# A change to a kernel

A Trainium2 kernel in raw Bass. Each change is traced through the code before it is run; then its result is given, and at the end why.

## The inputs

From the reference program:

~~~python
D_MODEL = 1024
BATCH = 1
SEQ = 256
DEPTH = 2
GRID_W = 64
CTX_LEN = 256
N_MIXERS = 2
N_HYENA = (DEPTH + N_MIXERS - 1) // N_MIXERS
N_MLSTM = DEPTH // N_MIXERS
N_SUB = 3
N_MOD = 3 * N_SUB
D_FF = 2816
NORM_EPS = 1e-6
POS_BASE = 10000.0
HY_ORDER = 2
HY_SHORT = 3
HY_EMB = 33
HY_BANDS = (HY_EMB - 1) // 2
HY_FILT_HIDDEN = 64
HY_DECAY_SLOW = -math.log(1e-2) / 1.5
HY_DECAY_FAST = -math.log(1e-2) / 0.3
ML_INNER = 2 * D_MODEL
ML_HEADS = 4
ML_HEAD_DIM = ML_INNER // ML_HEADS
ML_QKV_BLOCK = 4
ML_CONV = 3
ML_CHUNK = 64
ML_NORM_EPS = 1e-5
ML_FGATE_BIAS_LO = 3.0
ML_FGATE_BIAS_HI = 6.0
kernel_name = 'hyena_mlstm_macaron_dit'
~~~

The reference program's inputs, by name, type and shape:

~~~text
x: float32 [1, 256, 1024]
c: float32 [1, 1024]
ctx: float32 [1, 256, 1024]
c_ctx: float32 [1024]
ada_w: float32 [2, 1024, 9216]
ada_b: float32 [2, 9216]
norm_g: float32 [2, 3, 1024]
final_g: float32 [1024]
ffn_w_in: float32 [2, 2, 1024, 5632]
ffn_w_out: float32 [2, 2, 2816, 1024]
hy_w_in: float32 [1, 1024, 3072]
hy_b_in: float32 [1, 3072]
hy_conv_w: float32 [1, 3, 3072]
hy_conv_b: float32 [1, 3072]
hy_f_w1: float32 [1, 33, 64]
hy_f_b1: float32 [1, 64]
hy_f_w2: float32 [1, 64, 64]
hy_f_b2: float32 [1, 64]
hy_f_w3: float32 [1, 64, 4096]
hy_f_b3: float32 [1, 4096]
hy_f_freq: float32 [1, 2, 64]
hy_log_decay: float32 [1, 2, 2, 1024]
hy_skip: float32 [1, 2, 1024]
hy_w_out: float32 [1, 1024, 1024]
hy_b_out: float32 [1, 1024]
ml_w_up: float32 [1, 1024, 4096]
ml_conv_w: float32 [1, 3, 2048]
ml_conv_b: float32 [1, 2048]
ml_w_q: float32 [1, 512, 4, 4]
ml_w_k: float32 [1, 512, 4, 4]
ml_w_v: float32 [1, 512, 4, 4]
ml_w_gate: float32 [1, 6144, 16]
ml_b_gate: float32 [1, 16]
ml_norm_g: float32 [1, 2048]
ml_skip: float32 [1, 2048]
ml_w_down: float32 [1, 2048, 1024]
~~~

## The kernel

This version passes the check below. Parts that the changes do not touch are left out, as marked.

~~~python
import math
from contextlib import ExitStack
import numpy as np
import concourse.bass as bass
from concourse import mybir
F32 = mybir.dt.float32
F32R = mybir.dt.float32r
ALU = mybir.AluOpType
ACT = mybir.ActivationFunctionType
P = 128
D = 1024
KT = D // P
# ... lines 13 to 33 left out
ALLC, LATC = slice(0, TOK), slice(CTX, TOK)
# ... lines 35 to 38 left out
def column_places():
    at, n = {}, 0
# ... lines 41 to 45 left out
        at[name] = n
        n += k
    return at, n
def build(nc, dram):
    at, n_vec = column_places()
    with ExitStack() as ctx:
# ... lines 52 to 57 left out
        def over(name, shape, offset, dt=F32):
            return nc.alloc_sbuf_tensor_at(name, shape, dt, offset=offset)
        def sem(name):
            return ctx.enter_context(nc.semaphore(name))
        h = fixed("h", [P, KT, TOK])
        act_at = place[0]
# ... lines 64 to 72 left out
        scr_at = place[0]
        scratch = fixed("scratch", [P, 24, TOK])
        tmp_at = place[0]
# ... lines 76 to 78 left out
        vec = fixed("vec", [P, n_vec])
# ... lines 80 to 83 left out
        ident = fixed("ident", [P, P])
        ones = fixed("ones", [P, P])
        cols4 = fixed("cols4", [P, 2, 4])
        cond_pad = fixed("cond_pad", [P, KT, 32])
        rnorm = fixed("rnorm", [P, 2, KT])
        assert place[0] <= nc.sbuf_usable_end, place[0] - nc.sbuf_usable_end
        def col(name, i=0, n=1):
            return vec[:, at[name] + i:at[name] + i + n]
        hidden = scratch
        silu_g = over("silu_g", [P, 2, TOK], tmp_at)
        ada_part = over("ada_part", [P, 512], tmp_at + 4096)
        cond_bc = over("cond_bc", [P, 2, D], ada_at)
        ada_w = over("ada_w", [P, 2, D], ada_at + 8192)
        ada_prod = over("ada_prod", [P, D], scr_at + FT * TOK * 4)
        nrm = scr_at + 32768
        tn = over("tn", [P, 4, TOK], nrm)
        sq = over("sq", [P, 2, TOK], nrm + 8192)
        diag = over("diag", [P, 4, P], nrm + 12288)
        sq_sum = over("sq_sum", [P, TOK], nrm + 14336)
# ... lines 103 to 109 stand in the diff
        fk = over("fk", [P, 2, 2, 512], act_at + 4096)
        hsq = over("hsq", [P, 3, 2, TOK], act_at + 12288)
        fsq = over("fsq", [P, 2, 2, 512], act_at + 24576)
        fsmall = over("fsmall", [P, 384], tmp_at)
        ada_in = [ada_raw[:, 0], ada_raw[:, 1], over("ada_in2", [P, 4, 512], w_hi_at + 4 * BLK)[:],
                  over("ada_in3", [P, 4, 512], kst_at + 16384)[:], over("ada_in4", [P, 4, 512], kst_at + 24576)[:]]
# ... lines 116 to 128 stand in the diff
        v_tok = over("v_tok", [P, 4, INNER], kst_at)
        score = over("score", [P, HEADS, 2, TOK], scr_at)
        xs = over("xs", [P, IT, LAT], scr_at + 16384)
        xc_head = over("xc_head", [P, HT, TOK], scr_at + 32768)
        q_head = over("q_head", [P, HT, LAT], scr_at + 40960)
        xc = over("xc", [P, 2, TOK], scr_at + 45056)
        bd = over("bd", [P, 2, HT, 3, P], ada_at)
        zs = over("zs", [P, IT, LAT], scr_at + 32768)
        row_i = over("row_i", [P, 2, TOK], tmp_at)
# ... lines 138 to 153 left out
        ps = ctx.enter_context(nc.psum_tensor("ps", [P, 8, 512], F32))
        s_const, s_tok, s_pos = sem("const_loaded"), sem("tokens_loaded"), sem("pos_loaded")
        s_mlp, s_fdft = sem("mlp_loaded"), sem("filter_dft_loaded")
        s_w3 = [sem(f"w3_loaded{u}") for u in range(4)]
        s_decay = [sem(f"decay_loaded{u}") for u in range(4)]
        s_dft, s_bdt, s_mask, s_out = sem("dft_loaded"), sem("gate_w_loaded"), sem("mask_loaded"), sem("out_stored")
        w_loaded = [sem("w_loaded0"), sem("w_loaded1")]
        w_hi_done, w_lo_done, w_used = sem("w_hi_done"), sem("w_lo_done"), sem("w_used")
        ada_loaded = [sem(f"ada_loaded{s}") for s in range(5)]
        ada_used, ada_evac, ada_cols, ada_mods = sem("ada_used"), sem("ada_evac"), sem("ada_cols"), sem("ada_mods")
        cond_zero, cond_ready = sem("cond_zero"), sem("cond_ready")
        cond_loaded, cond_rows = sem("cond_rows_loaded"), sem("cond_rows_ready")
        adaw_loaded = [sem("adaw_loaded0"), sem("adaw_loaded1")]
        adaw_used, scales_ready, gates_ready = sem("adaw_used"), sem("scales_ready"), sem("gates_ready")
        h_ready, sq_ready, ss_done, std_ready = sem("h_ready"), sem("sq_ready"), sem("ss_done"), sem("std_ready")
        rstd_ready, diag_ready, rb_ready = sem("rstd_ready"), sem("diag_ready"), sem("rb_ready")
        tn_ready, uhi_ready, u_ready = sem("tn_ready"), sem("uhi_ready"), sem("u_ready")
        sq_added, in_free = sem("sq_added"), sem("in_free")
        coef_a_ready, coef_g_ready = sem("coef_a_ready"), sem("coef_g_ready")
        silu_done, mul_done = sem("silu_done"), sem("mul_done")
        in_hi, in_lo, y_done = sem("in_hi"), sem("in_lo"), sem("y_done")
        f_pe, f_act, f_dve = sem("filter_pe"), sem("filter_act"), sem("filter_dve")
        pad_zero, pad_ready, conv_step = sem("pad_zero"), sem("pad_ready"), sem("conv_step")
# ... lines 177 to 182 stand in the diff
        m_done, m_evac, q_done, q_evac = sem("m_done"), sem("m_evac"), sem("q_done"), sem("q_evac")
        v_done, v_evac, gates_out = sem("v_done"), sem("v_evac"), sem("gates_out")
        sc_done, sc_evac, z_evac = sem("sc_done"), sem("sc_evac"), sem("z_evac")
        sel_done, row_act, row_dve = sem("sel_done"), sem("row_act"), sem("row_dve")
        rcol_done, rcol_ready, bc_done, a_dve, a_exp = (
            sem("rcol_done"), sem("rcol_ready"), sem("bc_done"), sem("a_dve"), sem("a_exp"))
        pt_done, pt_evac, pv_done, pv_evac, stat_done = (
            sem("pt_done"), sem("pt_evac"), sem("pv_done"), sem("pv_evac"), sem("stat_done"))
        hn_norm = sem("hn_norm")
        hn_std, hn_ready, hnt_done, ym_step, ym_ready = (
            sem("hn_std"), sem("hn_ready"), sem("hnt_done"), sem("ym_step"), sem("ym_ready"))
        out_ready = sem("out_ready")
# ... lines 195 to 199 left out
            return 6 if n else 4
        def inv_bank(st):
            return 0 if st == 7 else 4
        ROW = {s: i + 1 for i, s in enumerate(
            ("zero", "gsum0", "gsum1", "i0", "f0", "i1", "f1", "abs", "lf", "cum0", "cum1", "cum2", "cum3", "g",
# ... lines 205 to 225 stand in the diff
        @block.sync
        def _(sp):
            def load_w(g, i=0):
                if g >= 2:
                    sp.wait_ge(w_lo_done, g - 1 + 2 * i)
# ... lines 231 to 238 left out
            sp.dma_start(vec[:], dram["vec"]).then_inc(s_mlp, 16)
            def filter_unit(u):
                if u >= 2:
                    sp.wait_ge(f_pe, PE_F[f"taps{u - 2}_1"])
                    sp.wait_ge(f_act, ACT_F[f"window{u - 2}"])
                sp.dma_start(w3aug[0:FILT + 1, u % 2], dram["w3aug"][u]).then_inc(s_w3[u], 16)
                sp.dma_start(edecay[:, u % 2].rearrange("p d c -> p (d c)"),
# ... lines 246 to 257 stand in the diff
            load_pairs(2, 22)
            load_w(46)
            sp.wait_ge(w_used, G_HYOUT)
            sp.dma_start(dft_h[:], dram["dft_f"]).then_inc(s_dft, 16)
            sp.dma_start(dft_i[:], dram["dft_i"]).then_inc(s_dft, 16)
            load_w(47)
            load_w(48)
            sp.wait_ge(pw_done, 8)
# ... lines 266 to 291 left out
        def _(pool):
# ... lines 293 to 298 left out
            pool.dma_start(cond_bc[:].rearrange("p c k -> p (c k)"),
                           dram["cond_rows"].to_broadcast([P, 2 * D])).then_inc(cond_loaded, 16)
# ... lines 301 to 310 left out
            for it in range(8):
                hd, jt = it // 2, it % 2
                pool.wait_ge(sc_evac, hd + 1)
                pool.tensor_tensor(score_b[:, hd, jt], score[:, hd, jt, LATC], mask[:, 1, jt], ALU.mult).then_inc(masked, 1)
                pool.wait_ge(masked, 2 * it + 1)
                pool.tensor_tensor(score[:, hd, jt, LATC], score[:, hd, jt, LATC], mask[:, 0, jt],
                                   ALU.mult).then_inc(masked, 1)
        @block.scalar
        def _(act):
# ... lines 320 to 338 left out
            def affine(n, cols):
# ... lines 340 to 343 left out
                for k in range(KT):
                    act.wait_ge(tn_ready, 8 * n + k + 1)
                    for c, cd in SEQS:
                        if c.start >= cols.start:
                            last = act.activation(act_hi[:, k, c], tn[:, k % 4, c], ACT.Identity,
# ... lines 349 to 365 left out
            def out_proj(o, cols, src, first_ready):
                g0, nb = OUT_BLOCKS[o], OUT_N[o]
                def split_in(b, i=0):
                    if b < 2:
                        first_ready(act, b)
                    else:
                        act.wait_ge(w_used, g0 + b - 1 + 2 * i)
                        if o == 1:
                            act.wait_ge(z_done, 8)
# ... lines 375 to 377 left out
                    act.activation(act_hi[:, s:s + 2, cols], src(b, i), ACT.Copy).then_inc(in_hi, 1)
# ... lines 379 to 382 left out
                def first():
# ... lines 384 to 398 left out
            def sine(stage):
                act.wait_ge(f_dve, DVE_F[f"arg{stage}_6"])
                act.activation(fmlp[0:FILT, 2 + stage, :], fmlp[0:FILT, 0, :], ACT.Sin).then_inc(f_act, 1)
            def windows(u):
                act.wait_ge(s_decay[u], 16)
                e = edecay[:, u % 2]
                act.activation(e, e, ACT.Exp).then_inc(f_act, 1)
                act.wait_ge(f_act, ACT_F[f"decay{u}"])
                if u > 0:
                    act.wait_ge(f_dve, DVE_F[f"taps{u - 1}"])
                for dr in range(2):
                    for t in range(2):
                        last = act.activation(window[:, dr, t], e[:, dr], ACT.Exp, scale=col("neg_t", t))
                last.then_inc(f_act, 1)
            def tap_squares(u):
                act.wait_ge(f_dve, DVE_F[f"taps{u}"])
                if u > 0:
                    act.wait_ge(f_pe, PE_F[f"sums{u - 1}"])
                act.activation(fsq[:], fk[:], ACT.Square).then_inc(f_act, 1)
            def token_squares(b):
                act.wait_ge(h_ready, 2 * b + 2)
# ... lines 420 to 454 stand in the diff
                first, rest = out_proj(n, cols, hidden_tiles(cols), lambda e, b: e.wait_ge(in_free, 2 * f + b + 1))
                ffn_in(f, cols, first)
                rest()
# ... lines 458 to 464 stand in the diff
            act.wait_ge(cond_loaded, 16)
            act.activation(cond_bc[:], cond_bc[:], ACT.Silu).then_inc(cond_rows, 1)
            ffn(0, 0, ALLC)
            affine(1, ALLC)
            split_w(G_HYIN + 1)
            def hy_in(j, i=0):
                for t in range(2):
# ... lines 472 to 478 left out
                    act.activation(pad[:, t, :, 1:257],
                                   ps[:, 2 * (j % 2) + t, :].rearrange("p (s n) -> p s n", s=2), ACT.Identity,
                                   bias=vec[:, bass.ds(at["hy_b_in"] + tile + 4 * i, 1)]).then_inc(pad_ready, 1)
                split_w(G_HYIN + j + 2, i)
            hy_in(0)
            hy_in(1)
            with act.Fori(0, 5) as i:
                hy_in(2, i)
                hy_in(3, i)
# ... lines 488 to 499 stand in the diff
            rest()
            squares(2, ALLC)
            affine(2, ALLC)
            split_w(G_FFN[1] + 1)
# ... lines 504 to 509 left out
            for j in range(8):
                for t in range(2):
# ... lines 512 to 518 left out
                    act.activation(pad[:, t, :, 1:257],
                                   ps[:, 2 * (j % 2) + t, :].rearrange("p (s n) -> p s n", s=2),
                                   ACT.Copy).then_inc(xm_ready, 1)
                if j % 2 == 0:
                    act.wait_ge(m_done, j // 2 + 1)
                    act.activation(bd[:, j // 2 % 2, :, 0, :], ps[:, 6, :].rearrange("p (a c) -> p a c", a=HT),
                                   ACT.Copy).then_inc(m_evac, 1)
# ... lines 526 to 532 left out
                for t in range(2):
                    tile = 2 * j + t
                    act.wait_ge(q_done, tile + 1)
                    act.activation(q_head[:, tile % HT, :], ps[:, 4 + t, 0:LAT], ACT.Copy).then_inc(q_evac, 1)
                for t in range(2):
                    tile = 2 * j + t
                    act.wait_ge(v_done, tile + 1)
                    act.activation(v_tok[:, :, tile * P:tile * P + P],
                                   ps[:, 6, :].rearrange("p (a c) -> p a c", a=4), ACT.Copy).then_inc(v_evac, 1)
                if j == 7:
# ... lines 543 to 545 left out
                    for g in (2, 3):
                        act.activation(gsum[32 * g:32 * g + 16, :], ps[32 * g:32 * g + 16, 7, :],
                                       ACT.Copy).then_inc(gates_out, 1)
                if j % 2:
                    act.wait_ge(sc_done, j // 2 + 1)
                    act.activation(score[:, j // 2], ps[:, 4:6, :], ACT.Copy, scale=DH ** -0.5).then_inc(sc_evac, 1)
# ... lines 552 to 621 left out
            first, rest = out_proj(4, LATC, lambda b, i: ym[:, bass.ds(2 * b + 4 * i, 2), :],
# ... lines 623 to 631 left out
        def _(dve):
# ... lines 633 to 638 left out
            def ada_copy(q):
                dve.wait_ge(ada_used, 2 * q + 2)
                if not isinstance(q, int) or q > 0:
                    dve.wait_ge(ada_cols, q)
                dve.tensor_copy(ada_part[:], ps[:, 4, :]).then_inc(ada_evac, 1)
# ... lines 644 to 690 left out
            def scaled(n, cols, final=False):
# ... lines 692 to 695 left out
                def lo(k):
# ... lines 697 to 699 left out
                    for c, cd in SEQS:
                        if c.start >= cols.start:
                            last = dve.scalar_tensor_tensor(act_lo[:, k, c], tn[:, k % 4, c],
# ... lines 703 to 705 left out
                for k in range(KT):
# ... lines 707 to 712 left out
                    for c, cd in SEQS:
                        if c.start >= cols.start:
                            last = dve.scalar_tensor_tensor(tn[:, k % 4, c], h[:, k, c], coef_a[:, n, k, cd:cd + 1],
# ... lines 716 to 727 left out
            def ffn_in(f, cols, first_out, c0=0, n_ada=0):
# ... lines 729 to 749 left out
                first = max(inner, 1)
# ... lines 751 to 754 left out
            def out_proj(o, cols):
# ... lines 756 to 771 left out
                def first():
                    split_in(0, src)
                    split_in(1, src)
                def rest(c0=None):
# ... lines 776 to 791 left out
                    for m in range(KT):
                        dve.wait_ge(y_done, 8 * o + m + 1)
                        for c, cd in SEQS:
                            if c.start >= cols.start:
                                last = dve.scalar_tensor_tensor(h[:, m, c], ps[:, m, c], coef_g[:, o, m, cd:cd + 1],
                                                                h[:, m, c], ALU.mult, ALU.add)
                        last.then_inc(h_ready, 1)
# ... lines 799 to 802 left out
            def ffn(f, n, cols, c0=0, n_ada=0):
                first, rest = out_proj(n, cols)
# ... lines 805 to 809 left out
            dve.memset(fmlp[FILT:FILT + 1, 3, :], 1.0).then_inc(f_dve, 1)
# ... lines 811 to 818 left out
            for stage in range(2):
                n = DVE_F[f"arg{stage}_0"] - 1
                dve.wait_ge(f_pe, PE_F[f"mlp{stage}"])
                bias = col("f_b1" if stage == 0 else "f_b2")[0:FILT]
                dve.tensor_scalar(X, ps[0:FILT, 2, 0:256], bias, col("f_freq", stage)[0:FILT],
                                  ALU.add, ALU.mult).then_inc(f_dve, 1)
                dve.wait_ge(f_dve, n + 1)
                dve.tensor_scalar(N, X, 1.0 / two_pi, magic, ALU.mult, ALU.add).then_inc(f_dve, 1)
                dve.wait_ge(f_dve, n + 2)
                dve.tensor_scalar(N, N, magic, None, ALU.subtract).then_inc(f_dve, 1)
                dve.wait_ge(f_dve, n + 3)
                dve.scalar_tensor_tensor(X, N, -c1, X, ALU.mult, ALU.add).then_inc(f_dve, 1)
                dve.wait_ge(f_dve, n + 4)
                dve.scalar_tensor_tensor(X, N, -c2, X, ALU.mult, ALU.add).then_inc(f_dve, 1)
                dve.wait_ge(f_dve, n + 5)
                dve.scalar_tensor_tensor(X, N, -c3, X, ALU.mult, ALU.add).then_inc(f_dve, 1)
                dve.wait_ge(f_dve, n + 6)
                dve.tensor_scalar(X, X, pi32, -pi32, ALU.min, ALU.max).then_inc(f_dve, 1)
            def taps(u):
                dve.wait_ge(f_act, ACT_F[f"window{u}"])
                if u > 0:
                    dve.wait_ge(f_act, ACT_F[f"squares{u - 1}"])
                for t in range(2):
                    dve.wait_ge(f_pe, PE_F[f"taps{u}_{t}"])
                    dve.tensor_tensor(fk[:, 0, t], ps[:, 2 * t, :], window[:, 0, t], ALU.mult)
                    last = dve.scalar_tensor_tensor(fk[:, 1, t], ps[:, 2 * t + 1, :], col("tap_mask", t),
                                                    window[:, 1, t], ALU.mult, ALU.mult)
                last.then_inc(f_dve, 1)
# ... lines 847 to 855 stand in the diff
                dve.wait_ge(f_dve, DVE_F[f"half{u}"])
                dve.tensor_tensor(fsq[:, 0, 0], fsq[:, 0, 0], fsq[:, 0, 1], ALU.add).then_inc(f_dve, 1)
            def add_token_squares(b):
                dve.wait_ge(f_act, ACT_F[f"hsq{b}"])
                if b > 1:
                    dve.wait_ge(f_dve, DVE_F[f"hadd{b - 2}"])
                dve.tensor_tensor(hsq[:, 0], hsq[:, 0], hsq[:, (0, 1, 2, 1)[b]], ALU.add).then_inc(f_dve, 1)
            taps(0)
            sum_diff(0)
            ada_copy(0)
# ... lines 866 to 881 stand in the diff
            add_token_squares(3)
            dve.wait_ge(f_dve, DVE_F["hadd2"])
            dve.tensor_tensor(sq_sum[:], hsq[:, 0, 0], hsq[:, 0, 1], ALU.add).then_inc(f_dve, 1)
# ... lines 885 to 890 stand in the diff
            rms_diag(0, ALLC)
# ... lines 892 to 901 stand in the diff
            dve.memset(pad[:], 0.0).then_inc(pad_zero, 1)
            def conv(dst, t, w0, wn, b0, tile, i, per, step_sem):
                def c(first):
                    return vec[:, bass.ds(first + tile + per * i, 1)]
                n = 3 * tile + 3 * per * i
                dve.tensor_scalar(dst, pad[:, t, :, 1:257], c(w0 + wn), c(b0), ALU.mult, ALU.add).then_inc(step_sem, 1)
                dve.wait_ge(step_sem, n + 1)
                dve.scalar_tensor_tensor(dst, pad[:, t, :, 0:256], c(w0), dst, ALU.mult, ALU.add).then_inc(step_sem, 1)
                dve.wait_ge(step_sem, n + 2)
                dve.scalar_tensor_tensor(dst, pad[:, t, :, 2:258], c(w0 + 2 * wn), dst,
                                         ALU.mult, ALU.add).then_inc(step_sem, 1)
            def hy_in(j, i=0):
                for t in range(2):
                    tile = 2 * j + t
                    dve.wait_ge(pad_ready, tile + 1 + 4 * i)
                    dst = hyp[:, bass.ds(tile + 4 * i, 1), :].rearrange("p a (s n) -> p (a s) n", s=2)
                    conv(dst, t, at["hy_conv_w"], 24, at["hy_conv_b"], tile, i, 4, conv_step)
                split_w(G_HYIN + j + 2, i)
            steps = [0]
# ... lines 921 to 927 stand in the diff
            own(dve.tensor_tensor(gb[:], coef_g[:, 1], b_out, ALU.mult))
            dve.wait_ge(hy_step, steps[0])
            for m in range(KT):
                for c, cd in SEQS:
                    ins = dve.tensor_scalar(h[:, m, c], h[:, m, c], gb[:, m, cd:cd + 1], None, ALU.add)
            own(ins)
            hy_in(1)
            with dve.Fori(0, 5) as i:
# ... lines 936 to 941 stand in the diff
                zr, zi, kr, ki = z[:, 0:2], z[:, 2:4], k[:, 0:2], k[:, 2:4]
                if st > 0:
                    dve.wait_ge(pw_done, st)
                if st > 1:
                    dve.wait_ge(z_done, st - 1)
                dve.wait_ge(fwd_evac, st + 1)
                dve.tensor_tensor(pwa[:], zi, ki, ALU.mult)
                own(dve.tensor_tensor(pwb[:], zr, ki, ALU.mult))
                dve.wait_ge(hy_step, steps[0])
                own(dve.tensor_tensor(zr, zr, kr, ALU.mult))
                own(dve.tensor_tensor(zi, zi, kr, ALU.mult))
                dve.wait_ge(hy_step, steps[0] - 1)
                dve.tensor_tensor(zr, zr, pwa[:], ALU.subtract)
                dve.wait_ge(hy_step, steps[0])
                dve.tensor_tensor(zi, zi, pwb[:], ALU.add).then_inc(pw_done, 1)
            def gate(st):
# ... lines 958 to 980 stand in the diff
            first, rest = out_proj(1, ALLC)
            first()
            gate(7)
            rest()
# ... lines 985 to 990 left out
            for kind in range(3):
                w = w4[:, kind].rearrange("p t (j a) -> p t j a", a=1).to_broadcast([P, IT, 4, 16])
                ins = dve.tensor_tensor(wg4[:, kind], wg4[:, kind], w, ALU.mult)
            ins.then_inc(comb_step, 1)
            dve.wait_ge(comb_step, 1)
            for kind in range(3):
                ins = dve.tensor_tensor(wg4[:, kind, :, 0:2], wg4[:, kind, :, 0:2], wg4[:, kind, :, 2:4], ALU.add)
            ins.then_inc(comb_step, 1)
            dve.wait_ge(comb_step, 2)
            for kind in range(3):
                ins = dve.tensor_tensor(wg4[:, kind, :, 0], wg4[:, kind, :, 0], wg4[:, kind, :, 1], ALU.add)
            ins.then_inc(comb_step, 1)
# ... lines 1003 to 1010 left out
            for j in range(8):
# ... lines 1012 to 1019 left out
                for t in range(2):
                    tile = 2 * j + t
                    dve.wait_ge(xc_ready, tile + 1)
                    dve.tensor_scalar(xs[:, tile, :], xc_head[:, tile % HT, LATC], col("ml_skip", tile), None,
                                      ALU.mult).then_inc(xs_done, 1)
# ... lines 1025 to 1033 left out
            for dr in range(2):
                dve.tensor_scalar(row_i[R, dr], ps[R, 4 + 2 * dr, :], col("b_gate", 2 * dr)[R], None,
                                  ALU.add).then_inc(row_dve, 1)
                dve.tensor_scalar(row_f[R, dr], ps[R, 5 + 2 * dr, :], col("b_gate", 2 * dr + 1)[R], None,
                                  ALU.add).then_inc(row_dve, 1)
# ... lines 1039 to 1132 left out
            first, rest = out_proj(4, LATC)
# ... lines 1134 to 1142 left out
        def _(pe):
# ... lines 1144 to 1153 left out
            def in_block(g, i, bank, cols, norm_n=None, frees=False):
# ... lines 1155 to 1158 left out
                for k in range(KT):
# ... lines 1160 to 1171 left out
                    if norm_n is not None:
                        pe.wait_ge(u_ready, 8 * norm_n + k + 1)
# ... lines 1174 to 1200 left out
            def square_sums(n, cols):
                if n == 0:
                    pe.wait_ge(f_dve, DVE_F["taps3"])
# ... lines 1204 to 1209 left out
            def rms_rows(n, cols):
                pe.wait_ge(diag_ready, n + 1)
                w = (cols.stop - cols.start) // P
                pe.matmul(ps[:, rb_bank(n), cols], ones[:], diag[:, 0:w, :], start=True, stop=True).then_inc(rb_ready, 1)
# ... lines 1214 to 1222 left out
            def ffn_in(f, n, cols):
                g0 = G_FFN[f]
                def step(p, i=0):
                    if p > 0:
                        pe.wait_ge(silu_done, NFI * f + p + i)
# ... lines 1228 to 1233 stand in the diff
                    step(1, i)
                step(NFI - 1)
            def out_proj(o, cols, between=None):
                g0, nb = OUT_BLOCKS[o], OUT_N[o]
                f = {0: 0, 2: 1, 3: 2, 5: 3}.get(o)
                if o == 0:
                    pe.wait_ge(f_act, ACT_F["std"])
# ... lines 1241 to 1246 left out
                def step(b, i=0):
# ... lines 1248 to 1256 left out
                    for k, m in turns:
                        if b == 0 and k == 0:
                            if o == 1 and m == 0:
                                pe.wait_ge(z_done, 8)
# ... lines 1261 to 1292 left out
            pe.matmul(ps[0:FILT, 2, 0:256], fsmall[0:EMB, 0:FILT], fsmall[0:EMB, FILT:FILT + 256],
                      start=True, stop=True).then_inc(f_pe, 1)
            keep_warm(7, 8)
            pe.wait_ge(f_act, ACT_F["sin0"])
            pe.matmul(ps[0:FILT, 2, 0:256], fsmall[0:FILT, FILT + 256:FILT + 320], fmlp[0:FILT, 2, :],
                      start=True, stop=True).then_inc(f_pe, 1)
            def taps(u):
                if u == 0:
# ... lines 1301 to 1306 stand in the diff
                        mm = pe.matmul(ps[:, 2 * t + dr, :], fmlp[0:FILT + 1, 3, t * P:t * P + P],
                                       w3aug[0:FILT + 1, u % 2, dr], start=True, stop=True)
# ... lines 1309 to 1325 stand in the diff
                    c = 16 + 4 * u + ct
                    mm = pe.matmul(ps[:, 5, c:c + 1], fsq[:, 0, 0, ct * P:ct * P + P], col("one"),
                                   start=True, stop=True)
                mm.then_inc(f_pe, 1)
            keep_warm(7, 8)
            taps(0)
            ada_pair(0)
            taps(1)
# ... lines 1334 to 1351 left out
            sums(3)
            ffn_in(0, 0, ALLC)
            out_proj(0, ALLC)
            def hy_in(j, i=0):
                if j >= 2:
# ... lines 1357 to 1362 stand in the diff
                hy_in(3, i)
            def turn(st):
                o, s, c = st // 4, st // 2 % 2, st % 2
                if o == 0:
                    pe.wait_ge(conv_step, 24)
                else:
                    pe.wait_ge(z_done, st - 3)
# ... lines 1370 to 1393 stand in the diff
                    pe.wait_ge(z_done, st)
                for ct in range(4):
                    for q in range(4):
                        mm = pe.matmul(ps[:, inv_bank(st) + ct // 2, ct % 2 * 256:ct % 2 * 256 + 256],
                                       zf[:, (st + 1) % 2, q, ct * P:ct * P + P], dft_i[:, q // 2, q % 2, :],
                                       start=q == 0, stop=q == 3)
                mm.then_inc(inv_done, 1)
# ... lines 1401 to 1426 left out
            def values(j, t):
                tile = 2 * j + t
                pe.wait_ge(v_evac, tile)
                for s in range(4):
                    n0 = 1 + (s % 2) * P
# ... lines 1432 to 1509 left out
            def turn_h(g):
                pe.wait_ge(a_exp, 16)
                for ct in range(8 * g, 8 * g + 8):
                    pe.wait_ge(hn_norm, 2 * (ct // HT + 1))
                    if g == 1:
                        pe.wait_ge(ym_step, 2 * (ct // 2) - 6)
# ... lines 1516 to 1539 left out
def constants():
    f = np.float32
    n = CTX
    t = np.arange(n, dtype=f)
    t_norm = (t / f(n - 1)).astype(f)
    bands = np.linspace(1e-4, BANDS - 1, BANDS, dtype=f)
# ... lines 1546 to 1553 stand in the diff
    ang_r, ang_c = np.arange(rows, dtype=f)[:, None] * omega, np.arange(64, dtype=f)[:, None] * omega
    row_emb = np.concatenate([np.sin(ang_r), np.cos(ang_r)], axis=-1)
    col_emb = np.concatenate([np.sin(ang_c), np.cos(ang_c)], axis=-1)
    emb = np.concatenate([np.broadcast_to(row_emb[:, None, :], (rows, 64, D // 2)),
                          np.broadcast_to(col_emb[None, :, :], (rows, 64, D // 2))], axis=-1).reshape(LAT, D)
    j, s = np.arange(LAT)[:, None], np.arange(LAT)[None, :]
    mask = np.stack([s <= j, s >= j]).astype(f).reshape(2, 2, P, LAT).transpose(2, 0, 1, 3)
    return {"t_norm": t_norm, "feats": feats, "dft_f": fwd.astype(f), "dft_i": inv.astype(f),
            "pos": emb.astype(f).T.reshape(KT, P, LAT).transpose(1, 0, 2), "mask": mask}
def lay_out(x, c, ctx, c_ctx, ada_w, ada_b, norm_g, final_g, ffn_w_in, ffn_w_out, hy_w_in, hy_b_in, hy_conv_w,
# ... lines 1564 to 1567 left out
    const = constants()
    at, n_vec = column_places()
# ... lines 1570 to 1588 left out
    vec = np.zeros((P, n_vec), f)
# ... lines 1590 to 1606 left out
    vec[:, at["cond"]:at["cond"] + 16] = np.stack([np.asarray(c_ctx), np.asarray(c)[0]]).reshape(2, KT, P).transpose(
        2, 1, 0).reshape(P, 16)
    vec[:FILT, at["f_freq"]:at["f_freq"] + 2] = np.asarray(hy_f_freq)[0].T
    vec[:FILT, at["f_b1"]] = hy_f_b1[0]
    vec[:FILT, at["f_b2"]] = hy_f_b2[0]
    vec[:HEADS, at["b_gate"]:at["b_gate"] + 4] = np.asarray(ml_b_gate)[0].reshape(4, HEADS).T
    vec[:, at["mean_w"]] = 1.0 / D
# ... lines 1614 to 1620 stand in the diff
    for g in range(4):
        for cd in range(2):
            vec[32 * g + cd, at["cond_sel"] + cd] = 1.0
    for g in range(4):
        for k in range(16):
            vec[32 * g + k, at["gate_sel"] + k] = 1.0
    fsmall = np.zeros((P, 384), f)
    fsmall[:EMB, 0:FILT] = hy_f_w1[0]
    fsmall[:EMB, FILT:FILT + 256] = const["feats"].T
# ... lines 1630 to 1662 left out
~~~

## The check

Each version is built for the chip and then run in the instruction-level simulator with its race detector on. The run must end, and the outputs must be finite and agree with the reference within bounds. A version can fail by a data race, a semaphore race, a deadlock, NaN or inf, wrong values, a read of memory that it has not written, or a refusal by the build. The simulator fills memory that was never written with NaN and refuses most reads of bytes that still belong to an earlier tile. The race detector takes semaphore waits and drains, with what follows from them, as order. Queue order serves between TensorE's matmuls and transposes, except in the row-tile case below; on another engine it does not order a compute instruction's write after an earlier compute instruction's read, whatever the distance. It also counts as data races, when nothing orders them, two engines on one PSUM bank and 32-partition quadrant, reads included; two matmuls from different row tiles of one tiling mode into one bank and quadrant; and two Pool instructions in which different Q7 cores both read or both write the same 16 partitions, the cores being counted from each operand's start partition. A wait on an engine's compute instruction covers its earlier compute instructions. Most reads of SBUF or PSUM bytes last written under another tensor's name are refused, padding included.

## Change 1, to the kernel above

~~~diff
--- before.py
+++ after.py
@@ -103,7 +103,7 @@
         w3aug = over("w3aug", [P, 2, 2, 512], scr_at)
         edecay = over("edecay", [P, 2, 2, 512], scr_at + 8192)
         fsd = over("fsd", [P, 2, 2, 512], scr_at + 16384)
-        dft_f = over("dft_f", [P, 2, 2, 256], scr_at + 24576)
+        dft_f = over("dft_f", [P, 2, 2, P], scr_at + 24576)
         pos = over("pos", [P, KT, LAT], scr_at + 32768)
         window = over("window", [P, 2, 2, 512], w_lo_at + 4 * BLK)
         fmlp = over("fmlp", [P, 4, 256], act_at)
@@ -116,13 +116,13 @@
         kst = over("kst", [P, 2, 4, D], kst_at)
         hyp = scratch
         pad = over("pad", [P, 2, 2, 258], tmp_at)
-        dft_h = over("dft_h", [P, 2, 2, 256], act_at + 24576)
+        dft_h = over("dft_h", [P, 2, 2, P], act_at + 24576)
         dft_i = over("dft_i", [P, 2, 2, 256], act_at + 28672)
         zt = over("zt", [P, 2, 2, 512], act_at)
         zf = over("zf", [P, 2, 4, 512], act_at + 8192)
         pwa = over("pwa", [P, 2, 512], tmp_at)
         gb = over("gb", [P, KT, 2], tmp_at + 6144)
-        gate_t = over("gate_t", [P, 4, 256], tmp_at)
+        kdiag = over("kdiag", [P, 4, 4, P], nrm)
         pwb = over("pwb", [P, 2, 512], tmp_at + 4096)
         wg4 = over("wg4", [P, 3, IT, 4, 16], kst_at)
         w4 = over("w4", [P, 3, IT, 4], kst_at + 24576)
@@ -177,6 +177,7 @@
         t_done, t_evac, fwd_done, fwd_evac = sem("t_done"), sem("t_evac"), sem("fwd_done"), sem("fwd_evac")
         pw_done, inv_done, z_done, hy_step = sem("pw_done"), sem("inv_done"), sem("z_done"), sem("hy_step")
         comb_step = sem("comb_step")
+        kd_ready, kd_done, k_folded, odd_ready = sem("kd_ready"), sem("kd_done"), sem("k_folded"), sem("odd_ready")
         masked = sem("masked")
         bd_loaded = [sem("bd_loaded0"), sem("bd_loaded1")]
         xm_ready, xc_step, xc_ready, xs_done = sem("xm_ready"), sem("xc_step"), sem("xc_ready"), sem("xs_done")
@@ -205,21 +206,19 @@
              "max0", "max1", "max2", "max3", "m"))}
         PE_F = {s: i + 1 for i, s in enumerate(
             ["mlp0", "mlp1", "taps0_0", "taps0_1", "taps1_0", "taps1_1",
-             "re0_0", "re0_1", "im0_0", "im0_1", "sums0", "taps2_0", "taps2_1",
-             "re1_0", "re1_1", "im1_0", "im1_1", "sums1", "taps3_0", "taps3_1",
-             "re2_0", "re2_1", "im2_0", "im2_1", "sums2",
-             "re3_0", "re3_1", "im3_0", "im3_1", "sums3"])}
+             "re0", "im0", "sums0", "taps2_0", "taps2_1", "re1", "im1", "sums1", "taps3_0", "taps3_1",
+             "re2", "im2", "sums2", "re3", "im3", "sums3"])}
         ACT_F = {s: i + 1 for i, s in enumerate(
-            ["sin0", "decay0", "window0", "sin1", "squares0", "decay1", "window1",
-             "re0_0", "re0_1", "im0_0", "im0_1", "hsq0", "hsq1", "decay2", "window2", "squares1",
-             "re1_0", "re1_1", "im1_0", "im1_1", "decay3", "window3", "hsq2", "hsq3", "squares2",
-             "re2_0", "re2_1", "im2_0", "im2_1", "squares3",
-             "re3_0", "re3_1", "im3_0", "im3_1", "std"])}
+            ["sin0", "decay0", "window0", "sin1", "squares0", "decay1", "window1", "re0", "im0", "decay2", "window2",
+             "squares1", "hsq0", "hsq1", "re1", "im1", "decay3", "window3", "hsq2", "hsq3", "squares2", "re2", "im2",
+             "squares3", "re3", "im3", "std"])}
         DVE_F = {s: i + 1 for i, s in enumerate(
             ["ones_row"] + [f"arg{g}_{k}" for g in range(2) for k in range(7)]
-            + ["taps0", "sum0", "diff0", "half0", "all0", "taps1", "sum1", "diff1", "hadd0", "half1", "all1",
-               "taps2", "sum2", "diff2", "hadd1", "hadd2", "hsum", "half2", "all2",
-               "taps3", "sum3", "diff3", "half3", "all3", "rstd"])}
+            + ["taps0", "sum0", "diff0", "half0", "all0",
+               "taps1", "re0", "im0", "sum1", "diff1", "hadd0", "half1", "all1",
+               "taps2", "re1", "im1", "sum2", "diff2", "hadd1", "hadd2", "hsum", "half2", "all2",
+               "taps3", "re2", "im2", "sum3", "diff3", "half3", "all3", "re3", "im3",
+               "skip", "rstd", "folded"])}
         A_STEPS = 9
         R = slice(0, HEADS)
         block = ctx.enter_context(nc.Block())
@@ -246,12 +245,12 @@
                              dram["log_decay"][u].to_broadcast([P, 1024])).then_inc(s_decay[u], 16)
             filter_unit(0)
             sp.dma_start(dft_f[:], dram["dft_f"]).then_inc(s_fdft, 16)
+            filter_unit(1)
             sp.dma_start(ones[:], dram["ones"]).then_inc(s_const, 16)
             sp.dma_start(ident[:], dram["ident"]).then_inc(s_const, 16)
-            filter_unit(1)
+            filter_unit(2)
             sp.dma_start(h[:], dram["tokens"]).then_inc(s_tok, 16)
             sp.dma_start(pos[:], dram["pos"]).then_inc(s_pos, 16)
-            filter_unit(2)
             load_w(0)
             filter_unit(3)
             load_w(1)
@@ -420,35 +419,32 @@
                 if b == 3:
                     act.wait_ge(f_dve, DVE_F["hadd0"])
                 act.activation(hsq[:, (0, 1, 2, 1)[b]], h[:, 2 * b:2 * b + 2, :], ACT.Square).then_inc(f_act, 1)
-            def spectrum_out(u, part):
-                for m in range(2):
-                    act.wait_ge(f_pe, PE_F[f"{('re', 'im')[part]}{u}_{m}"])
-                    act.activation(kst[:, u // 2, 2 * part + m, u % 2 * 512:u % 2 * 512 + 512], ps[:, 6 + m, :],
+            def spectrum_odd(u):
+                for part in range(2):
+                    act.wait_ge(f_pe, PE_F[f"{('re', 'im')[part]}{u}"])
+                    act.activation(kst[:, u // 2, 2 * part + 1, u % 2 * 512:u % 2 * 512 + 512], ps[:, 7 - 4 * part, :],
                                    ACT.Copy).then_inc(f_act, 1)
             sine(0)
             windows(0)
             sine(1)
             tap_squares(0)
             windows(1)
-            spectrum_out(0, 0)
-            spectrum_out(0, 1)
+            spectrum_odd(0)
+            windows(2)
+            tap_squares(1)
             token_squares(0)
             token_squares(1)
-            windows(2)
-            tap_squares(1)
-            spectrum_out(1, 0)
-            spectrum_out(1, 1)
+            spectrum_odd(1)
             windows(3)
             act.activation(col("warm"), col("one"), ACT.Sqrt)
             token_squares(2)
             token_squares(3)
             tap_squares(2)
-            spectrum_out(2, 0)
+            spectrum_odd(2)
             split_w(0)
-            spectrum_out(2, 1)
             root(0, ALLC)
             tap_squares(3)
-            spectrum_out(3, 0)
+            spectrum_odd(3)
             def hidden_tiles(cols):
                 return lambda b, i: hidden[:, bass.ds(2 * b + 4 * i, 2), cols]
             def ffn(f, n, cols):
@@ -458,7 +454,6 @@
                 squares(n + 1, cols)
             affine(0, ALLC)
             split_w(1)
-            spectrum_out(3, 1)
             act.wait_ge(f_pe, PE_F["sums3"])
             act.activation(rnorm[:].rearrange("p o c -> p (o c)"), ps[:, 5, 16:32], ACT.Sqrt,
                            bias=col("eps_filt")).then_inc(f_act, 1)
@@ -488,12 +483,13 @@
             for st in range(8):
                 act.wait_ge(t_done, st + 1)
                 if st >= 2:
-                    act.wait_ge(fwd_done, st - 1)
+                    act.wait_ge(fwd_done, 2 * st - 2)
                 act.activation(zt[:, st % 2], ps[:, 6:8, :], ACT.Copy).then_inc(t_evac, 1)
-                act.wait_ge(fwd_done, st + 1)
+                act.wait_ge(fwd_done, 2 * st + 1)
                 if st >= 2:
                     act.wait_ge(inv_done, st - 1)
-                act.activation(zf[:, (st + 1) % 2], ps[:, 0:4, :], ACT.Copy).then_inc(fwd_evac, 1)
+                act.activation(zf[:, (st + 1) % 2].rearrange("p (a t) n -> p a t n", t=2)[:, :, 1], ps[:, 2:4, :],
+                               ACT.Copy).then_inc(odd_ready, 1)
             first, rest = out_proj(1, ALLC, lambda b, i: hyp[:, 2 * b:2 * b + 2, :],
                                    lambda e, b: e.wait_ge(z_done, 7))
             first()
@@ -847,9 +843,15 @@
             def sum_diff(u):
                 dve.wait_ge(f_dve, DVE_F[f"taps{u}"])
                 if u > 0:
-                    dve.wait_ge(f_pe, PE_F[f"im{u - 1}_1"])
+                    dve.wait_ge(f_pe, PE_F[f"im{u - 1}"])
                 dve.tensor_tensor(fsd[:, 0], fk[:, 0], fk[:, 1], ALU.add).then_inc(f_dve, 1)
                 dve.tensor_tensor(fsd[:, 1], fk[:, 0], fk[:, 1], ALU.subtract).then_inc(f_dve, 1)
+            def spectrum_out(u, part):
+                dve.wait_ge(f_act, ACT_F[f"{('re', 'im')[part]}{u}"])
+                even = ps[:, 6 - 4 * part, :]
+                k = kst[:, u // 2, 2 * part:2 * part + 2, u % 2 * 512:u % 2 * 512 + 512]
+                dve.tensor_tensor(k[:, 0], even, k[:, 1], ALU.add)
+                dve.tensor_tensor(k[:, 1], even, k[:, 1], ALU.subtract).then_inc(f_dve, 1)
             def add_taps(u):
                 dve.wait_ge(f_act, ACT_F[f"squares{u}"])
                 dve.tensor_tensor(fsq[:, 0], fsq[:, 0], fsq[:, 1], ALU.add).then_inc(f_dve, 1)
@@ -866,16 +868,20 @@
             ada_bias(0)
             add_taps(0)
             taps(1)
+            spectrum_out(0, 0)
+            spectrum_out(0, 1)
+            sum_diff(1)
+            ada_copy(1)
             dve.wait_ge(s_tok, 16)
             dve.wait_ge(s_pos, 16)
             for m in range(KT):
                 dve.tensor_tensor(h[:, m, LATC], h[:, m, LATC], pos[:, m, :], ALU.add).then_inc(h_ready, 1)
-            sum_diff(1)
-            ada_copy(1)
             add_token_squares(1)
             ada_bias(1)
             add_taps(1)
             taps(2)
+            spectrum_out(1, 0)
+            spectrum_out(1, 1)
             sum_diff(2)
             ada_copy(2)
             add_token_squares(2)
@@ -885,6 +891,8 @@
             ada_bias(2)
             add_taps(2)
             taps(3)
+            spectrum_out(2, 0)
+            spectrum_out(2, 1)
             split_w(0)
             sum_diff(3)
             ada_copy(3)
@@ -892,10 +900,19 @@
             ada_bias(3)
             scales(0)
             add_taps(3)
+            spectrum_out(3, 0)
             scaled(0, ALLC)
+            spectrum_out(3, 1)
             split_w(1)
             dve.wait_ge(f_act, ACT_F["std"])
-            dve.reciprocal(rnorm[:], rnorm[:]).then_inc(f_dve, 1)
+            rn = rnorm[:].rearrange("p o c -> p (o c)")
+            dve.tensor_tensor(col("hy_skip", 0, 16), col("hy_skip", 0, 16), rn, ALU.mult).then_inc(f_dve, 1)
+            dve.reciprocal(rn, rn).then_inc(f_dve, 1)
+            dve.wait_ge(f_dve, DVE_F["rstd"])
+            for first in (at["hy_conv_w"], at["hy_conv_w"] + 24, at["hy_conv_w"] + 48, at["hy_conv_b"]):
+                w = vec[:, first + 8:first + 24]
+                last = dve.tensor_tensor(w, w, rn, ALU.mult)
+            last.then_inc(f_dve, 1)
             ffn(0, 0, ALLC, c0=0, n_ada=NFI)
             norm(1, ALLC)
             split_w(G_HYIN + 1)
@@ -921,7 +938,18 @@
             def own(ins):
                 steps[0] += 1
                 ins.then_inc(hy_step, 1)
+            dve.wait_ge(f_dve, DVE_F["folded"])
+            dve.wait_ge(u_ready, 16)
+            for u in range(4):
+                c = col("hy_skip", 4 * u, 4).rearrange("p (t a) -> p t a", a=1)
+                dve.tensor_tensor(kdiag[:, u], ident[:].rearrange("p (a c) -> p a c", a=1).to_broadcast([P, 4, P]),
+                                  c.to_broadcast([P, 4, P]), ALU.mult).then_inc(kd_ready, 1)
             hy_in(0)
+            for u in range(4):
+                dve.wait_ge(kd_done, u + 1)
+                k = kst[:, u // 2, 0:2, u % 2 * 512:u % 2 * 512 + 512]
+                dve.tensor_tensor(k, k, ps[:, 4 + u, :].rearrange("p (a n) -> p a n", a=1).to_broadcast([P, 2, 512]),
+                                  ALU.add).then_inc(k_folded, 1)
             gates(1)
             dve.wait_ge(coef_g_ready, 2)
             b_out = col("hy_b_out", 0, 8).rearrange("p (a b) -> p a b", b=1).to_broadcast([P, KT, 2])
@@ -936,6 +964,13 @@
                 hy_in(2, i)
                 hy_in(3, i)
             dve.wait_ge(conv_step, 72)
+            dve.wait_ge(k_folded, 4)
+            def butterfly(st):
+                dve.wait_ge(odd_ready, st + 1)
+                dve.wait_ge(fwd_done, 2 * st + 2)
+                z = zf[:, (st + 1) % 2].rearrange("p (a t) n -> p a t n", t=2)
+                dve.tensor_tensor(z[:, :, 0], ps[:, 0:2, :], z[:, :, 1], ALU.add)
+                dve.tensor_tensor(z[:, :, 1], ps[:, 0:2, :], z[:, :, 1], ALU.subtract).then_inc(fwd_evac, 1)
             def pointwise(st):
                 o, c = st // 4, st % 2
                 z, k = zf[:, (st + 1) % 2], kst[:, o, :, c * 512:c * 512 + 512]
@@ -958,23 +993,14 @@
                 o, s, c = st // 4, st // 2 % 2, st % 2
                 v = hyp[:, 4 * c:4 * c + 4, s * 256:s * 256 + 256]
                 x = hyp[:, 8 + 8 * o + 4 * c:12 + 8 * o + 4 * c, s * 256:s * 256 + 256]
-                dve.wait_ge(pw_done, min(st + 2, 8))
+                dve.wait_ge(inv_done, st + 1)
                 if st > 0:
                     dve.wait_ge(z_done, st)
-                for ct in range(4):
-                    ins = dve.tensor_scalar(gate_t[:, ct], v[:, ct], col("hy_skip", 8 * o + 4 * c + ct), None, ALU.mult)
-                own(ins)
-                dve.wait_ge(inv_done, st + 1)
-                dve.wait_ge(hy_step, steps[0])
-                for ct in range(4):
-                    ins = dve.scalar_tensor_tensor(gate_t[:, ct], ps[:, inv_bank(st) + ct // 2, ct % 2 * 256:ct % 2 * 256 + 256],
-                                                   rnorm[:, o, 4 * c + ct:4 * c + ct + 1], gate_t[:, ct],
-                                                   ALU.mult, ALU.add)
-                own(ins)
-                dve.wait_ge(hy_step, steps[0])
-                dve.tensor_tensor(v, gate_t[:], x, ALU.mult).then_inc(z_done, 1)
+                y = ps[:, inv_bank(st):inv_bank(st) + 2, :].rearrange("p b (t n) -> p (b t) n", t=2)
+                dve.tensor_tensor(v, y, x, ALU.mult).then_inc(z_done, 1)
             for st in range(9):
                 if st < 8:
+                    butterfly(st)
                     pointwise(st)
                 if 0 < st < 8:
                     gate(st - 1)
@@ -1228,6 +1254,8 @@
                     in_block(g0 + 2 * p, i, 0, cols, n if p == 0 else None)
                     if p > 0:
                         pe.wait_ge(mul_done, NFI * f + p + i)
+                    elif f == 0:
+                        pe.wait_ge(f_dve, DVE_F["im3"])
                     in_block(g0 + 2 * p + 1, i, 2, cols, frees=p == NFI - 1)
                 step(0)
                 with pe.Fori(0, NFI - 2) as i:
@@ -1301,6 +1329,8 @@
                     pe.wait_ge(f_act, ACT_F["sin1"])
                 else:
                     pe.wait_ge(f_dve, DVE_F[f"taps{u - 1}"])
+                if u >= 2:
+                    pe.wait_ge(f_dve, DVE_F[f"im{u - 2}"])
                 pe.wait_ge(s_w3[u], 16)
                 for t in range(2):
                     for dr in range(2):
@@ -1309,17 +1339,15 @@
                     mm.then_inc(f_pe, 1)
             def spectrum(u, part):
                 pe.wait_ge(f_dve, DVE_F[("sum", "diff")[part] + str(u)])
-                for m in range(2):
-                    if part == 1:
-                        pe.wait_ge(f_act, ACT_F[f"re{u}_{m}"])
-                    elif u > 0:
-                        pe.wait_ge(f_act, ACT_F[f"im{u - 1}_{m}"])
-                    elif m == 0:
-                        pe.wait_ge(s_fdft, 16)
-                    for t in range(2):
-                        mm = pe.matmul(ps[:, 6 + m, :], dft_f[:, part, t, m * P:m * P + P],
-                                       fsd[:, part, t], start=t == 0, stop=t == 1)
-                    mm.then_inc(f_pe, 1)
+                if u > 0:
+                    pe.wait_ge(f_dve, DVE_F[("re", "im")[part] + str(u - 1)])
+                elif part == 0:
+                    pe.wait_ge(s_fdft, 16)
+                if part == 1 and u < 3:
+                    pe.wait_ge(f_dve, DVE_F[f"taps{u + 1}"])
+                for t in range(2):
+                    mm = pe.matmul(ps[:, 6 - 4 * part + t, :], dft_f[:, part, t, :], fsd[:, part, t], start=True, stop=True)
+                mm.then_inc(f_pe, 1)
             def sums(u):
                 pe.wait_ge(f_dve, DVE_F[f"all{u}"])
                 for ct in range(4):
@@ -1357,6 +1385,9 @@
                     pe.wait_ge(pad_ready, 2 * j - 2 + 4 * i)
                 in_block(G_HYIN + j, i, 2 * (j % 2), ALLC, 1 if j == 0 else None)
             hy_in(0)
+            for u in range(4):
+                pe.wait_ge(kd_ready, u + 1)
+                pe.matmul(ps[:, 4 + u, :], ones[:], kdiag[:, u], start=True, stop=True).then_inc(kd_done, 1)
             hy_in(1)
             with pe.Fori(0, 5) as i:
                 hy_in(2, i)
@@ -1370,24 +1401,23 @@
                 if st > 0:
                     pe.wait_ge(t_evac, st)
                 else:
-                    pe.wait_ge(rb_ready, 2)
+                    pe.wait_ge(k_folded, 4)
                 for t in range(2):
                     for ct in range(4):
-                        n0 = s * 256 + t * P
-                        mm = pe.transpose(ps[:, 6 + t, ct * P:ct * P + P], hyp[:, 4 * c + ct, n0:n0 + P], ident[:])
+                        n = slice(s * 256 + t, s * 256 + 256, 2)
+                        mm = pe.transpose(ps[:, 6 + t, ct * P:ct * P + P], hyp[:, 4 * c + ct, n], ident[:])
                 mm.then_inc(t_done, 1)
             def forward(st):
                 pe.wait_ge(t_evac, st + 1)
-                if st > 0:
-                    pe.wait_ge(fwd_evac, st)
-                else:
+                if st == 0:
                     pe.wait_ge(s_dft, 32)
-                for part in range(2):
-                    for m in range(2):
-                        for t in range(2):
-                            mm = pe.matmul(ps[:, 2 * part + m, :], dft_h[:, part, t, m * P:m * P + P],
-                                           zt[:, st % 2, t, :], start=t == 0, stop=t == 1)
-                mm.then_inc(fwd_done, 1)
+                for t in (1, 0):
+                    if st > 0 and t == 0:
+                        pe.wait_ge(fwd_evac, st)
+                    for part in range(2):
+                        mm = pe.matmul(ps[:, 2 * t + part, :], dft_h[:, part, t, :], zt[:, st % 2, t, :],
+                                       start=True, stop=True)
+                    mm.then_inc(fwd_done, 1)
             def inverse(st):
                 pe.wait_ge(pw_done, st + 1)
                 if 0 < st < 7:
@@ -1546,8 +1576,11 @@
     ang = ((f(2.0 * math.pi / n) * t)[:, None] * bands[None, :]).astype(f)
     feats = np.concatenate([t_norm[:, None], np.cos(ang), -np.sin(ang)], axis=-1).astype(f)
     theta = np.pi * (2 * np.arange(n)[None, :] + 1) * np.arange(n)[:, None] / (2 * n)
-    fwd = np.stack([np.cos(theta), -np.sin(theta)]).reshape(2, 2, P, n).transpose(2, 0, 1, 3)
-    inv = (np.stack([np.cos(theta.T), -np.sin(theta.T)]) / n).reshape(2, 2, P, n).transpose(2, 0, 1, 3)
+    fwd = np.stack([np.cos(theta), -np.sin(theta)])[:, :, :P].reshape(2, P, 2, P).transpose(1, 0, 2, 3)
+    back = np.stack([np.cos(theta.T), -np.sin(theta.T)]) / n
+    mirror = back[:, ::-1][:, :P] * np.array([1.0, -1.0])[:, None, None]
+    inv = np.stack([back[:, :P], mirror], axis=1).transpose(2, 0, 1, 3)
+    feats = feats.reshape(P, 2, -1).transpose(1, 0, 2).reshape(n, -1)
     quarter = D // 4
     omega = (1.0 / (f(10000.0) ** (np.arange(quarter, dtype=f) / f(quarter)))).astype(f)
     rows = LAT // 64
@@ -1614,7 +1647,7 @@
     vec[:, at["eps_norm"]] = NORM_EPS
     vec[:, at["eps_ml"]] = 1e-5
     vec[:, at["eps_filt"]] = 1e-12
-    vec[:, at["neg_t"]:at["neg_t"] + 2] = -const["t_norm"].reshape(2, P).T
+    vec[:, at["neg_t"]:at["neg_t"] + 2] = -const["t_norm"].reshape(P, 2)
     vec[:, at["tap_mask"]:at["tap_mask"] + 2] = 1.0
     vec[0, at["tap_mask"]] = 0.0
     vec[:, at["one"]] = 1.0
~~~

### Trace

1. Hunks in order.
   - `dft_f`, `dft_h`: halved to [P,2,2,P].
   - `kdiag`: 8192 B at `nrm`; `gate_t` removed.
   - Semaphores `kd_ready`, `kd_done`, `k_folded`, `odd_ready` added.
   - PE_F, ACT_F, DVE_F renumbered.
   - SP: `filter_unit(1)` and `(2)` move earlier.
   - ACT: `spectrum_odd` copies banks 7 and 3 into `kst`; `zf` odd slots come from banks 2:4.
   - DVE: `spectrum_out` combines in `kst`; skip, norm and conv weights are folded; `kdiag` is built; `butterfly` added; `gate` becomes one product.
   - PE: spectrum uses banks 6,7 and 2,3; `kdiag` matmuls use banks 4 to 7; transposes step by 2; `fwd_done` rises twice per turn.
   - Constants: time reordered by parity, frequencies halved.

2. Tables against code.
   - ACT issues sin0, decay0, window0, sin1, squares0, decay1, window1, re0, im0, decay2, window2, squares1, hsq0, hsq1, re1, im1, decay3, window3, hsq2, hsq3, squares2, re2, im2, squares3, re3, im3. This equals ACT_F up to im3, with std last.
   - DVE issues taps1, re0, im0, sum1, diff1, hadd0, half1, all1, and so on up to all3, re3, im3, skip, rstd, folded. This equals DVE_F.

3. Do the filter waits form a cycle?
   - PE_F places taps1 before re0 and im0. PE im0 waits for DVE taps1, which itself waits for PE taps1, window1 and squares0.
   - PE taps2 waits for DVE im0, which needs ACT im0 and so PE im0, already issued.
   - For u=3, PE im3 waits for diff3 and im2, both before DVE re3. DVE im3 waits for ACT im3, which ACT issues before `affine(0)`; PE's im3 wait in `ffn_in` comes after its own im3. No cycle appears.

4. SP now blocks in `filter_unit(2)` before the tokens. It needs taps0_1 and window0, fed by `mlp` and unit 0, all issued earlier. It closes.

5. PSUM banks in the filter phase. Banks 2,3 serve taps t=1 and the im parts. PE im(u) waits for DVE taps(u+1); PE taps(u) waits for DVE im(u-2), which follows ACT's read of bank 3. Banks 6,7 are re-entered after DVE re(u-1). DVE reads bank 6 only after ACT has finished with 7. The square-sum bank for n=0 is in left-out lines.

6. Arithmetic. With mirror frequency n-1-f the angle becomes πt-θ, so the real part is E-O and the imaginary part is -(E-O). The code stores E-O for both, the conjugate, in signal and filter alike. The product is the conjugate product, and `mirror` multiplies the imaginary rows by -1. `feats`, `neg_t` and the transposes all place time 2p+t at partition p, half t; time 0 stays at row 0, column 0 for `tap_mask`. Values agree.

7. The folded skip. Adding skip·norm to both real rows is the spectrum of a delta. Conv weights and bias for tiles 8 to 23 take 1/norm, index 8o+4c+ct, matching x. `kdiag[:, u]` uses columns 4u..4u+3, matching `kst` unit u. The algebra holds.

8. `kdiag` lies over `tn` and hyp tiles 16 to 19. `dve.wait_ge(u_ready, 16)` comes first, and `kd_done` precedes DVE's conv writes of those tiles. `k_folded` 4 precedes the transposes into 6,7. `odd_ready` and `fwd_done` 2st+2 guard `butterfly`.

9. Same-engine neighbours in `spectrum_out`:
   `dve.tensor_tensor(k[:, 0], even, k[:, 1], ALU.add)`
   `dve.tensor_tensor(k[:, 1], even, k[:, 1], ALU.subtract).then_inc(f_dve, 1)`
   For u=0, part=0, k[:, 1] is `kst[:, 0, 1, 0:512]`. The first instruction reads those 2048 bytes per partition; the second overwrites them. Does anything order that write after the first's read? The first carries no increment, and no wait or drain stands between them. The ACT re0 wait precedes both. The check's rule says queue order on an engine other than TensorE does not order a write after an earlier read. The Trainium skill on VectorE, in its DRAIN section, describes a start-to-start gap that is not a visibility fence; the rule of the check settles the matter here. The pair is unordered.

10. Is this form guarded elsewhere? In `pointwise`, `pwa` and `pwb` read zi and zr, then `dve.wait_ge(hy_step, steps[0])` precedes the write of zr. Pool likewise reads `score` into `score_b`, then waits on `masked` before rewriting `score`. The new pair has no equivalent.

11. Further places. `butterfly` reads `z[:, :, 1]` in its add and writes it in the next subtract, again with no wait, on all eight turns. After std, `hy_skip` times `rn` reads `rnorm`, and `dve.reciprocal(rn, rn)` overwrites it immediately; the "skip" increment exists but nothing waits for it before the reciprocal. The later `rstd` wait covers only the weight products.

12. Weighing. Tables, waits, banks and mathematics hold in the printed lines. Three new write-after-read pairs on VectorE lack any wait; the earliest is `spectrum_out(0, 0)`, met on every schedule with no dependence on data. Numerically the in-order stream would likely give right values, so the detector should be the first to object. The forecast is a data race on `kst`.

Verdict before the run: it fails with a data race (chance of passing: 6 in 100).

### Result

The version passed the check. It also gave the right result on a Trainium2 chip.

## Why change 1 passed

A near version failed with a data race:

~~~text
RaceCondition: Single-core race (core 0)
WRITE(kdiag_97) without proper synchronization with prior op READ(tn_71) which is DVE instruction #343, but this WRITE is only synchronized with DVE instructions through #342.
[cut]
~~~

From that version to this one:

~~~diff
--- before.py
+++ after.py
@@ -940,4 +940,5 @@
                 ins.then_inc(hy_step, 1)
             dve.wait_ge(f_dve, DVE_F["folded"])
+            dve.wait_ge(u_ready, 16)
             for u in range(4):
                 c = col("hy_skip", 4 * u, 4).rearrange("p (t a) -> p t a", a=1)
~~~

The place most easily broken is the write of `kdiag`, laid at `nrm` over `tn`. Norm 1 on VectorE reads `tn[:, k % 4, c]` until its last `act_lo` product; VectorE itself then writes `kdiag[:, u]`. The increment counted by the wait on `DVE_F["folded"]` is older than those reads. `dve.wait_ge(u_ready, 16)` covers them: PE's `8 * norm_n + k + 1` gives 16 for norm 1, k = 7.

The near version lacked only this line. Its message names the write of `kdiag_97` and the read of `tn_71` by DVE instruction #343, synchronised only through #342. The deciding rule is the check's: VectorE queue order does not order a write after an earlier read.

The pairs blamed by the trace passed. In `spectrum_out`, `butterfly` and `dve.reciprocal(rn, rn)` the overwriting instruction also reads the same bytes in place; the `kdiag` write reads no `tn`. Likely the detector judges the write by that later read, the instruction's own. No message states this. The passing version contains these pairs unchanged, and the chip run gave the right result. The near version was not run on a chip.

The trace in hindsight. Step 9 went wrong. It took `dve.tensor_tensor(k[:, 1], even, k[:, 1], ALU.subtract)` as a plain write after the read by the add, and applied the check's sentence without asking whether an instruction that itself reads those bytes is treated alike. Step 11 repeated this for `butterfly` and the reciprocal, and step 12 called it certain on every schedule. The printed operands show the difference: all three overwriting instructions are in place, unlike `kdiag` over `tn`.

Step 10 drew support from weak parallels. In `pointwise` the wait precedes an in-place write too, but shows only caution, not need; the Pool pair's second instruction also overwrites `score` in place.

Step 8 did quote `dve.wait_ge(u_ready, 16)` and place `kdiag` over `tn`, but never worked out that 16 is norm 1's last tile or that the wait is for VectorE's own reads. Step 6's mirror algebra recounts correctly.

To carry over. When a new buffer is laid over one that the same VectorE queue has just read, check for a wait that reaches the last reader. Treat an overwrite by an instruction that also reads those bytes in place as a separate case, not as certain to be reported.
